# Order of the weight-slab split (high part on ScalarE, low part on VectorE) against the attention work within each step of the main projection and gate loop

A Trainium2 kernel in raw Bass, reviewed for correctness before it was run.

## The reference

~~~python
import math
import jax
import jax.numpy as jnp
from jax import lax
import numpy as np
D_MODEL = 1024
BATCH = 1
SEQ = 256
DEPTH = 1
HEAD_DIM = 64
N_MOBA_HEADS = 4
MOBA_BLOCK = 256
MOBA_TOPK = 3
MOBA_Q_CHUNK = 32
N_DIFF_HEADS = 4
DIFF_HEAD_DIM = 32
DIFF_Q_BLOCK = 128
N_POOL_GROUPS = 4
POOL_GROUP = 64
POOL_WINDOWS = (2, 4, 8, 16)
N_DSA_HEADS = 4
N_IDX_HEADS = 4
IDX_HEAD_DIM = 32
DSA_TOPK = 256
DSA_Q_CHUNK = 64
N_BRANCHES = 4
BRANCH_WIDTH = 256
D_FF = 4 * D_MODEL
N_ALIBI_HEADS = N_MOBA_HEADS + N_DIFF_HEADS + N_DSA_HEADS
NORM_EPS = 1e-6
NEG_INF = -1e30
MOBA_W = N_MOBA_HEADS * HEAD_DIM
DIFF_W = N_DIFF_HEADS * 2 * DIFF_HEAD_DIM
POOL_W = N_POOL_GROUPS * POOL_GROUP
DSA_W = N_DSA_HEADS * HEAD_DIM
IDX_Q_W = N_IDX_HEADS * IDX_HEAD_DIM
IN_SPLITS = (MOBA_W, MOBA_W, MOBA_W, DIFF_W, DIFF_W, DIFF_W, POOL_W,
             DSA_W, DSA_W, DSA_W, IDX_Q_W, IDX_HEAD_DIM, N_IDX_HEADS)
IN_PROJ_WIDTH = 3 * MOBA_W + 3 * DIFF_W + POOL_W + 3 * DSA_W + IDX_Q_W + IDX_HEAD_DIM + N_IDX_HEADS
kernel_name = 'hybrid_gated_moba_diff_pool_dsa'
def rms_norm(x, g):
    xf = x.astype(jnp.float32)
    y = xf * lax.rsqrt(jnp.mean(xf * xf, axis=-1, keepdims=True) + NORM_EPS)
    return (y * g.astype(jnp.float32)).astype(x.dtype)
def alibi_slopes():
    n = N_ALIBI_HEADS
    return jnp.asarray(2.0 ** (-8.0 * np.arange(1, n + 1) / n), dtype=jnp.float32)
def _chunks(fn, seq, size):
    starts = jnp.arange(seq // size, dtype=jnp.int32) * size
    out = jnp.moveaxis(lax.map(fn, starts), 0, 1)
    return out.reshape((out.shape[0], seq) + out.shape[3:])
def moba_attention(q, k, v, slopes):
    B, S, H, Dh = q.shape
    f32 = jnp.float32
    q, k, v = q.astype(f32), k.astype(f32), v.astype(f32)
    n_blk = -(-S // MOBA_BLOCK)
    pad = ((0, 0), (0, n_blk * MOBA_BLOCK - S), (0, 0), (0, 0))
    kp, vp = jnp.pad(k, pad), jnp.pad(v, pad)
    kb = kp.reshape(B, n_blk, MOBA_BLOCK, H, Dh).transpose(0, 3, 1, 2, 4)
    vb = vp.reshape(B, n_blk, MOBA_BLOCK, H, Dh).transpose(0, 3, 1, 2, 4)
    k_mean = kb.mean(axis=3)
    n_sel = min(MOBA_TOPK, n_blk)
    scale = Dh ** -0.5
    blk_ids = jnp.arange(n_blk)
    offs = jnp.arange(MOBA_BLOCK)
    b_ix = jnp.arange(B)[:, None, None, None]
    h_ix = jnp.arange(H)[None, None, :, None]
    m = slopes[None, None, :, None]
    def chunk(start):
        qc = lax.dynamic_slice_in_dim(q, start, MOBA_Q_CHUNK, axis=1)
        t = start + jnp.arange(MOBA_Q_CHUNK)
        cur = start // MOBA_BLOCK
        gate = jnp.einsum('bqhd,bhnd->bqhn', qc, k_mean)
        gate = jnp.where(blk_ids < cur, gate, NEG_INF)
        _, sel = lax.top_k(gate, n_sel)
        kg = kb[b_ix, h_ix, sel]
        vg = vb[b_ix, h_ix, sel]
        s_sel = jnp.einsum('bqhd,bqhnkd->bqhnk', qc, kg) * scale
        pos_sel = sel[..., None] * MOBA_BLOCK + offs
        dist_sel = (t[None, :, None, None, None] - pos_sel).astype(f32)
        s_sel = jnp.where((sel < cur)[..., None], s_sel - m[..., None] * dist_sel, NEG_INF)
        k_own = lax.dynamic_slice_in_dim(kp, cur * MOBA_BLOCK, MOBA_BLOCK, axis=1)
        v_own = lax.dynamic_slice_in_dim(vp, cur * MOBA_BLOCK, MOBA_BLOCK, axis=1)
        s_own = jnp.einsum('bqhd,bkhd->bqhk', qc, k_own) * scale
        dist_own = (t[:, None] - (cur * MOBA_BLOCK + offs)[None, :]).astype(f32)[None, :, None, :]
        s_own = jnp.where(dist_own >= 0, s_own - m * dist_own, NEG_INF)
        s_all = jnp.concatenate([s_sel.reshape(B, MOBA_Q_CHUNK, H, n_sel * MOBA_BLOCK), s_own], axis=-1)
        p = jax.nn.softmax(s_all, axis=-1)
        p_sel = p[..., :n_sel * MOBA_BLOCK].reshape(B, MOBA_Q_CHUNK, H, n_sel, MOBA_BLOCK)
        p_own = p[..., n_sel * MOBA_BLOCK:]
        return (jnp.einsum('bqhnk,bqhnkd->bqhd', p_sel, vg)
                + jnp.einsum('bqhk,bkhd->bqhd', p_own, v_own))
    return _chunks(chunk, S, MOBA_Q_CHUNK)
def diff_attention(q, k, v, slopes, lam, lambda_init, subln_g):
    B, S, H, _, dh = q.shape
    f32 = jnp.float32
    q, k, v = q.astype(f32), k.astype(f32), v.astype(f32)
    scale = dh ** -0.5
    s_pos = jnp.arange(S)
    m = slopes[:, None, None, None]
    def block(start):
        qb = lax.dynamic_slice_in_dim(q, start, DIFF_Q_BLOCK, axis=1)
        t = start + jnp.arange(DIFF_Q_BLOCK)
        dist = (t[:, None] - s_pos[None, :]).astype(f32)
        s = jnp.einsum('bqhmd,bshmd->bhmqs', qb, k) * scale
        s = jnp.where(dist >= 0, s - m * dist, NEG_INF)
        p = jax.nn.softmax(s, axis=-1)
        a = p[:, :, 0] - lam * p[:, :, 1]
        return jnp.einsum('bhqs,bshe->bqhe', a, v)
    o = _chunks(block, S, DIFF_Q_BLOCK)
    o = o * lax.rsqrt(jnp.mean(o * o, axis=-1, keepdims=True) + NORM_EPS) * subln_g
    return o * (1.0 - lambda_init)
def pool_mixer(u, w_pool, pool_scale):
    B, S, _ = u.shape
    uf = u.astype(jnp.float32)
    cs = jnp.cumsum(uf, axis=1)
    t = jnp.arange(S)
    outs = []
    for g, w in enumerate(POOL_WINDOWS):
        c_g = cs[..., g * POOL_GROUP:(g + 1) * POOL_GROUP]
        lower = jnp.pad(c_g[:, :S - w], ((0, 0), (w, 0), (0, 0)))
        cnt = jnp.minimum(t + 1, w).astype(jnp.float32)[None, :, None]
        outs.append((c_g - lower) / cnt - uf[..., g * POOL_GROUP:(g + 1) * POOL_GROUP])
    d = jnp.stack(outs, axis=2)
    y = jnp.einsum('bsgc,gce->bsge', d, w_pool).reshape(B, S, POOL_W)
    return (y * pool_scale).astype(u.dtype)
def dsa_attention(q, k, v, iq, ik, iw, slopes):
    B, S, H, Dh = q.shape
    f32 = jnp.float32
    q, k, v = q.astype(f32), k.astype(f32), v.astype(f32)
    iq, ik = iq.astype(f32), ik.astype(f32)
    iw = iw.astype(f32) * N_IDX_HEADS ** -0.5
    n_sel = min(DSA_TOPK, S // 4)
    s_pos = jnp.arange(S)
    b_ix = jnp.arange(B)[:, None, None]
    m = slopes[None, None, :, None]
    def chunk(start):
        qc = lax.dynamic_slice_in_dim(q, start, DSA_Q_CHUNK, axis=1)
        iqc = lax.dynamic_slice_in_dim(iq, start, DSA_Q_CHUNK, axis=1)
        iwc = lax.dynamic_slice_in_dim(iw, start, DSA_Q_CHUNK, axis=1)
        t = start + jnp.arange(DSA_Q_CHUNK)
        rel = jax.nn.relu(jnp.einsum('bqhd,bsd->bqhs', iqc, ik) * IDX_HEAD_DIM ** -0.5)
        score = jnp.einsum('bqhs,bqh->bqs', rel, iwc)
        score = jnp.where(s_pos[None, None, :] <= t[None, :, None], score, NEG_INF)
        _, sel = lax.top_k(score, n_sel)
        kg = k[b_ix, sel]
        vg = v[b_ix, sel]
        dist = (t[None, :, None] - sel).astype(f32)[:, :, None, :]
        s = jnp.einsum('bqhd,bqnhd->bqhn', qc, kg) * Dh ** -0.5
        s = jnp.where(dist >= 0, s - m * dist, NEG_INF)
        p = jax.nn.softmax(s, axis=-1)
        return jnp.einsum('bqhn,bqnhd->bqhd', p, vg)
    return _chunks(chunk, S, DSA_Q_CHUNK)
def hybrid_layer(x, c_act, layer, slopes, w_ada, b_ada, norm1_g, w_in, diff_lambda, diff_subln_g,
                 w_pool, pool_scale, w_gate, b_gate, w_branch, w_out, norm2_g, w_ff1, w_ff2):
    B, S, D = x.shape
    f32 = jnp.float32
    mod = (c_act @ w_ada + b_ada)[:, None, :]
    sh1, sc1, g1, sh2, sc2, g2 = jnp.split(mod, 6, axis=-1)
    h = rms_norm(x, norm1_g) * (1.0 + sc1) + sh1
    proj = h @ w_in
    offsets = np.cumsum(IN_SPLITS)[:-1].tolist()
    aq, ak, av, bq, bk, bv, pu, dq, dk, dv, iq, ik, iw = jnp.split(proj, offsets, axis=-1)
    slopes_a, slopes_b, slopes_d = slopes[0::3], slopes[1::3], slopes[2::3]
    y_a = moba_attention(aq.reshape(B, S, N_MOBA_HEADS, HEAD_DIM), ak.reshape(B, S, N_MOBA_HEADS, HEAD_DIM),
                         av.reshape(B, S, N_MOBA_HEADS, HEAD_DIM), slopes_a).reshape(B, S, MOBA_W)
    lambda_init = 0.8 - 0.6 * math.exp(-0.3 * layer)
    lq1, lk1, lq2, lk2 = diff_lambda.astype(f32)
    lam = jnp.exp(jnp.sum(lq1 * lk1)) - jnp.exp(jnp.sum(lq2 * lk2)) + lambda_init
    qk_shape = (B, S, N_DIFF_HEADS, 2, DIFF_HEAD_DIM)
    y_b = diff_attention(bq.reshape(qk_shape), bk.reshape(qk_shape),
                         bv.reshape(B, S, N_DIFF_HEADS, 2 * DIFF_HEAD_DIM), slopes_b, lam, lambda_init,
                         diff_subln_g.astype(f32)).reshape(B, S, DIFF_W)
    y_c = pool_mixer(pu, w_pool, pool_scale)
    y_d = dsa_attention(dq.reshape(B, S, N_DSA_HEADS, HEAD_DIM), dk.reshape(B, S, N_DSA_HEADS, HEAD_DIM),
                        dv.reshape(B, S, N_DSA_HEADS, HEAD_DIM), iq.reshape(B, S, N_IDX_HEADS, IDX_HEAD_DIM),
                        ik, iw, slopes_d).reshape(B, S, DSA_W)
    terms = []
    for i, y in enumerate((y_a, y_b, y_c, y_d)):
        gate = jax.nn.sigmoid((h @ w_gate[i] + b_gate[i]).astype(f32))
        terms.append(gate * (y.astype(x.dtype) @ w_branch[i]))
    merged = (terms[0] + terms[1] + terms[2] + terms[3]).astype(x.dtype)
    x = x + g1 * (merged @ w_out)
    h2 = rms_norm(x, norm2_g) * (1.0 + sc2) + sh2
    ff = jnp.square(jax.nn.relu(h2 @ w_ff1)) @ w_ff2
    return x + g2 * ff
def setup_inputs(seed: int = 0) -> dict:
    key = jax.random.key(seed)
    ks = jax.random.split(key, 20)
    D = D_MODEL
    def nrm(k, shape, scale):
        return jax.random.normal(k, shape, jnp.float32) * scale
    return {
        'x': nrm(ks[0], (BATCH, SEQ, D), 1.0),
        'c': nrm(ks[1], (BATCH, D), 1.0),
        'w_ada': nrm(ks[2], (DEPTH, D, 6 * D), 0.5 * D ** -0.5),
        'b_ada': nrm(ks[3], (DEPTH, 6 * D), 0.02),
        'norm1_g': 1.0 + nrm(ks[4], (DEPTH, D), 0.02),
        'w_in': nrm(ks[5], (DEPTH, D, IN_PROJ_WIDTH), D ** -0.5),
        'diff_lambda': nrm(ks[6], (DEPTH, 4, DIFF_HEAD_DIM), 0.1),
        'diff_subln_g': 1.0 + nrm(ks[7], (DEPTH, 2 * DIFF_HEAD_DIM), 0.02),
        'w_pool': nrm(ks[8], (DEPTH, N_POOL_GROUPS, POOL_GROUP, POOL_GROUP), POOL_GROUP ** -0.5),
        'pool_scale': 1.0 + nrm(ks[9], (DEPTH, POOL_W), 0.1),
        'w_gate': nrm(ks[10], (DEPTH, N_BRANCHES, D, D), D ** -0.5),
        'b_gate': nrm(ks[11], (DEPTH, N_BRANCHES, D), 0.02),
        'w_branch': nrm(ks[12], (DEPTH, N_BRANCHES, BRANCH_WIDTH, D), BRANCH_WIDTH ** -0.5),
        'w_out': nrm(ks[13], (DEPTH, D, D), D ** -0.5),
        'norm2_g': 1.0 + nrm(ks[14], (DEPTH, D), 0.02),
        'w_ff1': nrm(ks[15], (DEPTH, D, D_FF), D ** -0.5),
        'w_ff2': nrm(ks[16], (DEPTH, D_FF, D), D_FF ** -0.5),
        'final_norm_g': 1.0 + nrm(ks[17], (D,), 0.02),
    }
def reference(x, c, w_ada, b_ada, norm1_g, w_in, diff_lambda, diff_subln_g, w_pool, pool_scale,
              w_gate, b_gate, w_branch, w_out, norm2_g, w_ff1, w_ff2, final_norm_g):
    slopes = alibi_slopes()
    c_act = jax.nn.silu(c)
    for l in range(DEPTH):
        x = hybrid_layer(x, c_act, l, slopes, w_ada[l], b_ada[l], norm1_g[l], w_in[l], diff_lambda[l],
                         diff_subln_g[l], w_pool[l], pool_scale[l], w_gate[l], b_gate[l], w_branch[l],
                         w_out[l], norm2_g[l], w_ff1[l], w_ff2[l])
    return rms_norm(x, final_norm_g)
_drawn_inputs = setup_inputs
def setup_inputs(seed=0):
    import zlib
    import numpy as np
    out = dict(_drawn_inputs(seed))
    spreads = {}
    factors = {'norm1_g': 4.557,
     'diff_lambda': 8.0,
     'diff_subln_g': 53.653,
     'pool_scale': 3.74,
     'b_gate': 8.0,
     'norm2_g': 19.935,
     'final_norm_g': 24.362}
    for name, (base, spread) in spreads.items():
        noise = np.random.default_rng([zlib.crc32(name.encode()), seed]).standard_normal(out[name].shape)
        drawn = base * np.exp(spread * noise) if base else spread * noise
        out[name] = jnp.asarray(drawn.astype(out[name].dtype))
    for name, factor in factors.items():
        out[name] = (out[name] * factor).astype(out[name].dtype)
    return out
~~~

## The kernel before

This version passed the check below.

Parts that the change does not touch are left out, as marked.

~~~python
import math
from contextlib import ExitStack
import numpy as np
import concourse.bass as bass
from concourse import mybir
P = 128
SEQ = 256
DM = 1024
KT = DM // P
TT = SEQ // P
SC = 256
SLAB = KT * SC
NP = DM // SC
DFF = 4 * DM
NH = 4
HD = 64
DHD = 32
IDXW = NH * DHD + DHD + NH
TOPK = SEQ // 4
EPS = 1e-6
NEG = -1e30
TAKEN = -3e38
LAMBDA_INIT = 0.8 - 0.6 * math.exp(-0.3 * 0)
WINDOWS = (2, 4, 8, 16)
PAD = 16
N_SLOPES = 3 * NH
RAW = 3
SPL = 4
LEAD = 3
# ... lines 30 to 33 left out
ALU = mybir.AluOpType
ACT = mybir.ActivationFunctionType
AX = mybir.AxisListType.X
COL = {}
# ... lines 38 to 42 left out
PROJ = ["idx", "dq", "dk", "aq", "ak", "av", "bq", "bk", "bv", "pu", "dv"]
MIXERS = ["a", "c", "b", "d"]
W = [("proj", n, 0) for n in PROJ]
# ... lines 46 to 48 left out
NW = len(W)
J = {w: j for j, w in enumerate(W)}
JP = {n: J[("proj", n, 0)] for n in PROJ}
GRING = 3
G = []
# ... lines 54 to 57 left out
EMPTY = {}
USES = [0] * GRING
for _w, _g in zip(W, G):
    if _w[0] == "branch":
        for _n in range(NP):
            EMPTY[_g + _n] = ("prod", NP * MIXERS.index(_w[1]) + _n + 1)
    elif _w[0] == "out":
        EMPTY[_g] = ("x2", _w[2] + 1)
    else:
        USES[_g % GRING] += 1
        EMPTY[_g] = ("bank", USES[_g % GRING])
ADA = list(range(4, 24))
ADA0 = 4
ADA_GROUP = {9 + 2 * i: ADA0 + i for i in range(12)}
ORDER = [("ada", a) for a in range(ADA0)] + [("w", j) for j in range(LEAD)]
for _j in range(NW):
    if _j + LEAD < NW:
        ORDER.append(("w", _j + LEAD))
    if _j in ADA_GROUP:
        ORDER.append(("ada", ADA_GROUP[_j]))
POS = {x: s for s, x in enumerate(ORDER)}
NORD = len(ORDER)
FADA = ADA0 + len(ADA_GROUP)
FF_SLABS = 2 * NP
FF_ALL = FF_SLABS + 1
assert FF_ALL % RAW == 0 and FF_SLABS % SPL == 0
VROW = {"c": 0, "b_ada": 8, "norm1": 56, "norm2": 64, "b_gate": 72, "pool": 104}
NVEC = 106
# ... lines 86 to 94 left out
def build(nc, x, c, w_ada, b_ada, norm1_g, w_in, diff_lambda, diff_subln_g, w_pool, pool_scale,
          w_gate, b_gate, w_branch, w_out, norm2_g, w_ff1, w_ff2, final_norm_g, out):
    with ExitStack() as ctx:
        def sb(name, shape, dt=F32):
            return ctx.enter_context(nc.sbuf_tensor(name, shape, dt))
        def over(name, at, shape):
            return nc.alloc_sbuf_tensor_at(name, shape, F32R, offset=at)
        def sem(name):
            return ctx.enter_context(nc.semaphore(name))
# ... lines 104 to 122 left out
        NB = NH * (P + SEQ)
# ... lines 124 to 171 left out
        bank = [ctx.enter_context(nc.psum_tensor(f"bank{b}", [P, 512], F32)) for b in range(3)]
        att = ctx.enter_context(nc.psum_tensor("att", [P, 3, 512], F32))
        adab = ctx.enter_context(nc.psum_tensor("adab", [P, 512], F32))
        misc = ctx.enter_context(nc.psum_tensor("misc", [P, 512], F32))
# ... lines 176 to 271 left out
        MISC = ["vec", "shift", "iw", "pv_a", "yt_a", "pv_b0", "pool", "pv_b1", "yt_b", "pv_d", "yt_d"]
        ATT = [("idx", 1), ("s_a", 1), ("t_a", 2), ("s_b0", 1), ("t_b0", 2), ("s_b1", 1),
               ("t_b1", 2), ("s_d", 1), ("t_d", 2)]
        attn = [n for n, _ in ATT]
        SOFT = ["a", "b0", "b1", "d"]
        YS = ["a", "c", "b", "d"]
# ... lines 278 to 283 left out
        def _(sp):
# ... lines 285 to 294 left out
            with sp.Fori(0, DFF // DM) as ch:
                for k in range(FF_ALL):
                    s = NORD + k
                    sp.wait_ge(slab_done, ch * FF_ALL + (s - RAW + 1))
                    if k < NP:
                        src = w_ff1[0, :, bass.ts(ch * NP + k, SC)]
                    elif k == NP:
                        src = w_ada[0, :, bass.ts(ch + ADA[FADA], SC)]
                    else:
# ... lines 304 to 311 left out
        def _(pool):
# ... lines 313 to 321 left out
            nc.gpsimd.memset(ones[:, :], 1.0).then_inc(consts_ready, 1)
            for t, lo, n in ((0, 0, P), (1, P, SEQ)):
                settle(nc.gpsimd.iota(causal[:, lo:lo + n], [[1, n]], base=-t * P, channel_multiplier=-1,
                                      allow_small_or_imprecise_dtypes=True))
                last = nc.gpsimd.affine_select(out=causal[:, lo:lo + n], in_=causal[:, lo:lo + n],
                                               compare_op=ALU.is_ge, fill=NEG, base=t * P, pattern=[[-1, n]],
                                               channel_multiplier=1)
# ... lines 329 to 342 left out
            pool.wait_ge(bias_ready, 3)
            for lo, n, at in ((0, P, 0), (P, SEQ, NH * P)):
                b = bias[2][:, at:at + NH * n].rearrange("p (h n) -> p h n", h=NH)
                last = nc.gpsimd.tensor_tensor(b, b, score[:, lo:lo + n].unsqueeze(1).broadcast_to([P, NH, n]), ALU.add)
            last.then_inc(dbias_ready, 1)
            for i in range(NP, NP * len(MIXERS)):
# ... lines 349 to 358 left out
        def _(act):
# ... lines 360 to 399 left out
            for i in range(2):
# ... lines 401 to 403 left out
                nc.scalar.copy(shift_rows[i], attf[0:1, 1024:1536] if i == 0 else misc[0:1, :]).then_inc(row_read, 1)
            def hi(j):
                s = POS[("w", j)]
                landed(act, s)
# ... lines 408 to 417 left out
                else:
                    nc.scalar.copy(w_hi[:, j % SPL, :], raw[:, s % RAW, :]).then_inc(hi_done, 1)
            hi(0)
            for k in range(KT):
                act.wait_ge(xn_ready, 1)
# ... lines 423 to 428 left out
            def hi_ff(k, ch):
                j = NW + k
                landed(act, NORD + k + (1 if k >= NP else 0), ch)
                act.wait_ge(slab_used, ch * FF_SLABS + (j - SPL + 1))
                nc.scalar.copy(w_hi[:, j % SPL, :], raw[:, (NORD + k + (1 if k >= NP else 0)) % RAW, :])\
                    .then_inc(hi_done, 1)
            def keep(dst, j):
                act.wait_ge(slab_used, j + 1)
                b = G[j] % GRING
                nc.scalar.copy(dst, bank[b][:, :].rearrange("p (t s) -> p t s", t=2)).then_inc(bank_read[b], 1)
            def soft(name, scale):
                r = SOFT.index(name)
                act.wait_ge(shift_ready, r + 1)
                for h in range(NH):
                    nc.scalar.activation(prob[:, S0(h)], prob[:, S0(h)], ACT.Exp, bias=nmax[:, h:h + 1], scale=scale,
                                         accum_out=rsum[:, h:h + 1])
                    last = nc.scalar.activation(prob[:, S1(h)], prob[:, S1(h)], ACT.Exp, bias=nmax[:, NH + h:NH + h + 1],
                                                scale=scale, accum_out=rsum[:, NH + h:NH + h + 1])
                last.then_inc(prob_ready, 1)
            def keep_probT(name):
                act.wait_ge(att_ready, attn.index("t_" + name) + 1)
                nc.scalar.copy(probT[:, 0:1024], attf[:, 0:1024]).then_inc(att_read, 1)
            def y_hi_of(name, user):
                i = YS.index(name)
                act.wait_ge(misc_ready, misc_n(user))
                if i >= 2:
                    act.wait_ge(slab_used, J[("branch", MIXERS[i - 2], 0)] + 1)
                src = misc[:, :].rearrange("p (t s) -> p t s", t=2)
                if user == "pool":
                    for t in range(2):
                        last = nc.scalar.activation(y_hi[:, i % 2, t, :], src[:, t, :], ACT.Copy,
                                                    scale=vT[:, VROW["pool"] + t:VROW["pool"] + t + 1])
                    last.then_inc(yhi_ready, 1)
                else:
                    nc.scalar.copy(y_hi[:, i % 2, :, :], src).then_inc(yhi_ready, 1)
            def gate(j):
                _, m, n = W[j]
                i = MIXERS.index(m)
                act.wait_ge(slab_used, j + 1)
                if i >= 1:
                    act.wait_ge(prod_ready, NP * (i - 1) + n + 1)
                b = G[j] % GRING
                for t in range(2):
                    col = "abcd".index(m) * KT + 2 * n + t
                    last = nc.scalar.activation(tg[:, n, t * SEQ:(t + 1) * SEQ], bank[b][:, t * SEQ:(t + 1) * SEQ],
                                                ACT.Tanh, bias=hgate[:, col:col + 1], scale=0.5)
                last.then_inc(bank_read[b], 1)
            for j in range(1, LEAD):
                hi(j)
            places = {"dq": dqT, "dk": dkT, "aq": qk_a, "ak": qk_b, "av": v0, "bq": qk_a, "bk": qk_b, "bv": v1,
                      "dv": v0, "idx": idxT}
            for j in range(NW + 1):
                if j >= 1:
                    kind, name, n = W[j - 1]
                    if kind == "proj":
                        keep(uT[:, :, PAD:] if name == "pu" else places[name], j - 1)
                    elif kind == "gate":
                        gate(j - 1)
                if j + LEAD < NW:
                    hi(j + LEAD)
                if j == 2:
                    act.wait_ge(att_ready, attn.index("idx") + 1)
                    nc.scalar.activation(prob, attf, ACT.Relu, scale=DHD ** -0.5).then_inc(att_read, 1)
                if j == 3:
                    build_bias(0, HD ** -0.5)
                if j == 4:
                    build_bias(1, DHD ** -0.5)
                if j == 5:
                    build_bias(2, HD ** -0.5)
                if j == 6:
                    act.wait_ge(lam_ready, 1)
                    nc.scalar.activation(lams[:, 2:4], lams[:, 0:2], ACT.Exp).then_inc(th_ready, 1)
                    soft("a", HD ** -0.5)
                if j == 8:
                    keep_probT("a")
                if j == 9:
                    soft("b0", DHD ** -0.5)
                if j == 10:
                    y_hi_of("a", "yt_a")
                if j == 11:
                    keep_probT("b0")
                if j == 12:
                    soft("b1", DHD ** -0.5)
                if j == 13:
                    y_hi_of("c", "pool")
                if j == 14:
                    keep_probT("b1")
                if j == 15:
                    soft("d", HD ** -0.5)
                if j == 17:
                    keep_probT("d")
                if j == 19:
                    y_hi_of("b", "yt_b")
                if j == 23:
                    y_hi_of("d", "yt_d")
                if j == NW - NP:
                    nc.scalar.activation(root[:, 3:4], eps[:, 0:1], ACT.Sqrt)
                    for n in range(NP):
                        act.wait_ge(added, NP * (len(MIXERS) - 2) + n + 1)
                        nc.scalar.mul(g_hi[:, 2 * n:2 * n + 2, :],
                                      merged[:, n * 2 * SEQ:(n + 1) * 2 * SEQ].rearrange("p (t s) -> p t s", t=2),
                                      0.5).then_inc(mhi_ready, 1)
                if j > NW - NP:
                    n = j - 1 - (NW - NP)
                    act.wait_ge(x2_ready, n + 1)
                    nc.scalar.activation(sq[:, 2 * n:2 * n + 2, :], xT[:, 2 * n:2 * n + 2, :], ACT.Square)\
                        .then_inc(sq_ready, 1)
                if j + LEAD >= NW and j + LEAD - NW < NP - 1:
                    hi_ff(j + LEAD - NW, 0)
            act.wait_ge(ss_ready, 2)
            nc.scalar.activation(root[:, 0:2], attf[:, 0:2], ACT.Sqrt, bias=eps[:, 0:1], scale=1.0 / DM)\
                .then_inc(root_ready, 1)
            for k in range(KT):
                act.wait_ge(xn_ready, 2 + k)
                nc.scalar.activation(h_hi[:, k, :], xn[:, k, :], ACT.Identity, bias=mod[:, 24 + k:25 + k],
                                     scale=aff[:, 1, k:k + 1]).then_inc(hin_hi, 1)
            hi_ff(NP - 1, 0)
            act.dma_start(gf, final_norm_g.partition_broadcast(P)).then_inc(gf_landed, 16)
            def chunk(ch, last_chunk):
                for k in range(NP):
                    b = k % 2
                    act.wait_ge(slab_used, ch * FF_SLABS + (NW + k + 1))
                    nc.scalar.activation(tg[:, k, :], bank[b][:, :], ACT.Relu).then_inc(bank_read[b], 1)
                    act.wait_ge(bank_read[b], ch * 2 + (USES[b] + k // 2 + 1))
                    nc.scalar.activation(f_hi[:, 2 * k:2 * k + 2, :],
                                         tg[:, k, :].rearrange("p (t s) -> p t s", t=2), ACT.Square).then_inc(f_hi_ready, 1)
                    hi_ff(NP + k, ch)
                if not last_chunk:
                    for k in range(NP):
                        hi_ff(k, ch + 1)
            with act.Fori(0, DFF // DM - 1) as ch:
                chunk(ch, False)
            chunk(DFF // DM - 1, True)
            for half in range(2):
                for t in range(TT):
                    act.wait_ge(nat_ready, 2 * half + t + 1)
                    nc.scalar.activation(scratch[:, (2 * half + t) * 512:(2 * half + t + 1) * 512], natb[2 * t + half], ACT.Square,
                                         accum_out=rsum[:, 2 * t + half:2 * t + half + 1]).then_inc(nat_sq, 1)
            act.wait_ge(rstd_ready, 3)
            nc.scalar.activation(rinv[:, 0:2], nmax[:, 0:2], ACT.Sqrt, bias=eps[:, 0:1], scale=1.0 / DM)\
                .then_inc(root_ready, 1)
        @block.vector
        def _(dve):
            step = Count(dve_step)
            def settle(ins):
                step.inc(ins)
                dve.wait_ge(dve_step, step.n)
            V = nc.vector
            dve.wait_ge(vec_ready, 1)
            V.tensor_copy(vT[:, :], misc[:, 0:NVEC]).then_inc(vt_ready, 1)
            dve.wait_ge(vt_ready, 1)
            V.tensor_scalar(hgate[:, :], vT[:, VROW["b_gate"]:VROW["b_gate"] + NH * KT], 0.5, None, ALU.mult)\
             .then_inc(misc_read, 1)
            dve.wait_ge(th_ready, 1)
            settle(V.scalar_tensor_tensor(cact[:, 1, :], cact[:, 0, :], 1.0, vT[:, 0:KT], ALU.add, ALU.mult))
            V.tensor_scalar(cact[:, 0, :], cact[:, 1, :], 0.5, None, ALU.mult).then_inc(cact_ready, 1)
            dve.wait_ge(cact_ready, 1)
            def spread(n):
                dve.wait_ge(root_ready, n)
                settle(V.reciprocal(root[:, 0:2], root[:, 0:2]))
                for t in range(TT):
                    last = V.tensor_scalar(yn[:, t * P:(t + 1) * P], ident[:, :], root[:, t:t + 1], None, ALU.mult)
                last.then_inc(diag_ready, 1)
                dve.wait_ge(wide_ready, n)
                V.tensor_copy(rstd[:, :], attf[:, 0:SEQ]).then_inc(rstd_ready, 1)
            def ada_chain(a, s, ch=0, par=None):
# ... lines 595 to 610 left out
            def ada_keep(a, ch=0):
                q = ADA[a]
                dve.wait_ge(ada_sum, ch + (a + 1))
                if q in (4, 5, 6, 7, 16, 17, 18, 19):
# ... lines 615 to 618 left out
                    V.scalar_tensor_tensor(aff[:, i, k:k + 2], mod[:, 2 * q:2 * q + 2], 1.0, vT[:, g + k:g + k + 2],
                                           ALU.add, ALU.mult).then_inc(ada_read, 1)
                elif a >= FADA:
                    V.tensor_tensor(mod[:, bass.ds(ch * 2 + 2 * q, 2)], adab[:, 0:2],
                                    vT[:, bass.ds(ch * 2 + (8 + 2 * q), 2)], ALU.add).then_inc(ada_read, 1)
# ... lines 624 to 626 left out
            def h_lo_of(k, i):
# ... lines 628 to 634 left out
                V.tensor_tensor(h_lo[:, k, :], t, h_hi[:, k, :].bitcast(F32), ALU.subtract).then_inc(hin, 1)
            def lo(j):
                s = POS[("w", j)]
                dve.wait_ge(hi_done, j + 1)
# ... lines 639 to 654 left out
            for a in range(2, ADA0):
                ada_keep(a - 2)
                ada_chain(a, POS[("ada", a)])
            lo(0)
            ada_keep(ADA0 - 2)
            dve.wait_ge(misc_ready, 1)
# ... lines 661 to 671 left out
            def lo_ff(k, ch):
                j = NW + k
                s = NORD + k + (1 if k >= NP else 0)
                dve.wait_ge(hi_done, ch * FF_SLABS + (j + 1))
# ... lines 676 to 709 left out
                        last = V.scalar_tensor_tensor(y_lo[:, i % 2, t, :], src, vT[:, VROW["pool"] + t:VROW["pool"] + t + 1],
                                                      y_hi[:, i % 2, t, :].bitcast(F32), ALU.mult, ALU.subtract)
                    else:
                        last = V.tensor_tensor(y_lo[:, i % 2, t, :], src, y_hi[:, i % 2, t, :].bitcast(F32), ALU.subtract)
                last.then_inc(misc_read, 1)
            def topk(rounds):
                for _ in range(rounds):
                    for t, r in ((0, slice(0, P)), (1, slice(P, P + SEQ))):
                        V.max(top8[:, t, :], score[:, r])
                    settle(V.memset(lams[:, 6:7], 0.0))
                    for t, r in ((0, slice(0, P)), (1, slice(P, P + SEQ))):
                        ins = V.match_replace(score[:, r], top8[:, t, :], score[:, r], TAKEN)
                    settle(ins)
            def pool_windows(t):
                u = uT[:, t, :]
                cur, nxt = u, win[:, 0, :]
                w = 1
                small, large = WINDOWS[2 * t], WINDOWS[2 * t + 1]
                bufs = 0
                while w < small:
                    nxt = win[:, bufs % 2, :]
                    settle(V.tensor_tensor(nxt[:, PAD:], cur[:, PAD:], cur[:, PAD - w:PAD + SEQ - w], ALU.add))
                    cur, w, bufs = nxt, 2 * w, bufs + 1
                nxt = win[:, bufs % 2, :]
                V.tensor_tensor(nxt[HD:P, PAD:], cur[HD:P, PAD:], cur[HD:P, PAD - w:PAD + SEQ - w], ALU.add)
                settle(V.tensor_copy(nxt[0:HD, PAD:], cur[0:HD, PAD:]))
                settle(V.tensor_tensor(nxt[:, PAD:], nxt[:, PAD:], icnt[:, t, :], ALU.mult))
                return V.tensor_tensor(u[:, PAD:], nxt[:, PAD:], u[:, PAD:], ALU.subtract)
            for j in range(1, LEAD):
                lo(j)
            for j in range(NW + 1):
                if j >= 1 and W[j - 1][0] == "branch":
                    i = MIXERS.index(W[j - 1][1])
                    for n in range(NP):
                        g = G[j - 1] + n
                        b = g % GRING
                        if n < NP - 1:
                            dve.wait_ge(branch_out, (NP - 1) * i + n + 1)
                        else:
                            dve.wait_ge(slab_used, j)
                        bank_empty(dve, G[j - 1 - NP + n])
                        if i == 0:
                            dst = merged[:, n * 2 * SEQ:(n + 1) * 2 * SEQ]
                        else:
                            dst = prod[:, n % 2, :]
                            if NP * i + n - 2 >= NP:
                                dve.wait_ge(added, NP * (i - 1) + n - 1)
                        V.scalar_tensor_tensor(dst, tg[:, n, :], 1.0, bank[b][:, :], ALU.add, ALU.mult)\
                         .then_inc(prod_ready, 1)
                if j >= 1 and W[j - 1][0] == "out":
                    n = W[j - 1][2]
                    b = G[j - 1] % GRING
                    dve.wait_ge(slab_used, j)
                    for t in range(2):
                        k = 2 * n + t
                        last = V.scalar_tensor_tensor(xT[:, k, :], bank[b][:, t * SEQ:(t + 1) * SEQ], mod[:, 16 + k:17 + k],
                                                      xT[:, k, :], ALU.mult, ALU.add)
                    last.then_inc(x2_ready, 1)
                if j - 2 in ADA_GROUP:
                    ada_keep(ADA_GROUP[j - 2])
                if j == 1:
                    dve.wait_ge(misc_ready, misc_n("iw"))
                    V.tensor_scalar(iw[:, :, :], misc[:, 0:TT * NH].rearrange("p (t h) -> p t h", t=TT),
                                    NH ** -0.5, None, ALU.mult).then_inc(misc_read, 1)
                    dve.wait_ge(consts_ready, 4)
                    settle(V.tensor_scalar(score[:, :], causal[:, :], NEG / 2, NEG, ALU.is_lt, ALU.mult))
                if j == 2:
                    dve.wait_ge(att_read, 1)
                    for h in range(NH):
                        for t, r, s in ((0, slice(0, P), S0(h)), (1, slice(P, P + SEQ), S1(h))):
                            ins = V.scalar_tensor_tensor(score[:, r], prob[:, s], iw[:, t, h:h + 1], score[:, r],
                                                         ALU.mult, ALU.add)
                        settle(ins)
                if j == 3 or j == 4:
                    topk(3)
                if j == 5:
                    topk(TOPK // 8 - 6)
                    V.tensor_scalar(score[:, :], score[:, :], TAKEN / 2, NEG, ALU.is_gt, ALU.mult).then_inc(sel_ready, 1)
                if j == 6:
                    shift("a", 0, HD ** -0.5)
                if j == 7:
                    invert("a")
                    settle(V.reciprocal(icnt[:, :, :], icnt[:, :, :]))
                if j == 8:
                    keep_probT("a")
                if j == 9:
                    dve.wait_ge(misc_ready, misc_n("pv_a"))
                    V.tensor_tensor(heads(yn[:, :]), heads(misc[:, :]), wide(rinv[:, :]), ALU.mult).then_inc(misc_read, 1)
                    shift("b0", 1, DHD ** -0.5)
                if j == 10:
                    y_lo_of("a", "yt_a")
                    invert("b0")
                if j == 11:
                    keep_probT("b0")
                    bank_empty(dve, G[JP["pu"]])
                    dve.wait_ge(consts_ready, 6)
                    settle(pool_windows(0))
                    pool_windows(1).then_inc(d_ready, 1)
                if j == 12:
                    dve.wait_ge(misc_ready, misc_n("pv_b0"))
                    V.tensor_tensor(heads(prod[:, 0, :]), heads(misc[:, :]), wide(rinv[:, :]), ALU.mult)\
                     .then_inc(misc_read, 1)
                    shift("b1", 1, DHD ** -0.5)
                    dve.wait_ge(th_ready, 2)
                    settle(V.tensor_tensor(lams[:, 4:5], lams[:, 2:3], lams[:, 3:4], ALU.subtract))
                    settle(V.tensor_scalar(lams[:, 5:6], lams[:, 4:5], LAMBDA_INIT, None, ALU.add))
                if j == 13:
                    y_lo_of("c", "pool")
                    invert("b1")
                    settle(V.tensor_scalar(rs[:, 0, :], rinv[:, :], lams[:, 5:6], None, ALU.mult))
                if j == 14:
                    keep_probT("b1")
                if j == 15:
                    dve.wait_ge(misc_ready, misc_n("pv_b1"))
                    V.tensor_tensor(heads(yn[:, :]), heads(misc[:, :]), wide(rs[:, 0, :]), ALU.mult).then_inc(misc_read, 1)
                    shift("d", 2, HD ** -0.5)
                if j == 17:
                    invert("d")
                    keep_probT("d")
                if j == 19:
                    y_lo_of("b", "yt_b")
                if j == 20:
                    dve.wait_ge(misc_ready, misc_n("pv_d"))
                    V.tensor_tensor(heads(yn[:, :]), heads(misc[:, :]), wide(rinv[:, :]), ALU.mult).then_inc(misc_read, 1)
                if j == 23:
                    y_lo_of("d", "yt_d")
                if j == NW - NP:
                    for n in range(NP):
                        dve.wait_ge(mhi_ready, n + 1)
                        V.scalar_tensor_tensor(g_lo[:, 2 * n:2 * n + 2, :].rearrange("p t s -> p (t s)"),
                                               merged[:, n * 2 * SEQ:(n + 1) * 2 * SEQ], 0.5,
                                               g_hi[:, 2 * n:2 * n + 2, :].rearrange("p t s -> p (t s)").bitcast(F32),
                                               ALU.mult, ALU.subtract).then_inc(m_ready, 1)
                if j + LEAD < NW:
                    lo(j + LEAD)
                elif j + LEAD - NW < NP - 1:
                    lo_ff(j + LEAD - NW, 0)
                if j in ADA_GROUP:
                    a = ADA_GROUP[j]
                    ada_chain(a, POS[("ada", a)])
                if j == 15:
                    settle(V.tensor_tensor(yn[:, :], prod[:, 0, :], yn[:, :], ALU.subtract))
                    settle(V.tensor_tensor(prod[:, 0, :], yn[:, :], yn[:, :], ALU.mult))
                    settle(V.reduce_sum(rs[:, 1, :], heads(prod[:, 0, :]), AX))
                    settle(V.tensor_scalar(rs[:, 1, :], rs[:, 1, :], 1.0 / HD, EPS, ALU.mult, ALU.add))
                if j == 16:
                    settle(V.tensor_scalar(rs[:, 2, :].bitcast(I32), rs[:, 1, :].bitcast(I32), -0.5, float(0x5F3759DF),
                                           ALU.mult, ALU.add))
                    settle(V.tensor_scalar(rs[:, 1, :], rs[:, 1, :], -0.5, None, ALU.mult))
                    for _ in range(4):
                        settle(V.tensor_tensor(rs[:, 3, :], rs[:, 2, :], rs[:, 2, :], ALU.mult))
                        settle(V.tensor_tensor(rs[:, 3, :], rs[:, 3, :], rs[:, 1, :], ALU.mult))
                        settle(V.scalar_tensor_tensor(rs[:, 2, :], rs[:, 3, :], 1.5, rs[:, 2, :], ALU.add, ALU.mult))
                if j == 17:
                    settle(V.tensor_tensor(heads(yn[:, :]), heads(yn[:, :]), wide(rs[:, 2, :]), ALU.mult))
                    V.tensor_tensor(heads(yn[:, :]), heads(yn[:, :]), subg[:, :].unsqueeze(1).broadcast_to([P, 8, HD]),
                                    ALU.mult).then_inc(y_ready, 1)
            spread(2)
            for k in range(KT):
                h_lo_of(k, 1)
            lo_ff(NP - 1, 0)
            ada_chain(FADA, NORD + NP, 0, 0)
            def chunk(ch, last_chunk):
                for k in range(NP):
                    b = k % 2
                    dve.wait_ge(bank_read[b], ch * 2 + (USES[b] + k // 2 + 1))
                    V.tensor_tensor(prod[:, b, :], tg[:, k, :], tg[:, k, :], ALU.mult).then_inc(f_sq, 1)
                    dve.wait_ge(f_sq, ch * NP + (k + 1))
                    dve.wait_ge(f_hi_ready, ch * NP + (k + 1))
                    V.tensor_tensor(f_lo[:, 2 * k:2 * k + 2, :].rearrange("p t s -> p (t s)"), prod[:, b, :],
                                    f_hi[:, 2 * k:2 * k + 2, :].rearrange("p t s -> p (t s)").bitcast(F32), ALU.subtract)\
                     .then_inc(f_ready, 1)
                    lo_ff(NP + k, ch)
                if not last_chunk:
                    for k in range(NP):
                        lo_ff(k, ch + 1)
                        if k == 2:
                            ada_keep(FADA, ch)
                    ada_chain(FADA, NORD + NP, ch + 1, 0)
                else:
                    ada_keep(FADA, ch)
            with dve.Fori(0, DFF // DM - 1) as ch:
                chunk(ch, False)
            chunk(DFF // DM - 1, True)
            dve.wait_ge(ada_read, len(ADA))
            for n in range(NP):
                dve.wait_ge(slab_used, NW + FF_SLABS * (DFF // DM - 1) + NP + n + 1)
                for t in range(2):
                    k = 2 * n + t
                    last = V.scalar_tensor_tensor(xT[:, k, :], accb[n][:, t * SEQ:(t + 1) * SEQ], mod[:, 40 + k:41 + k],
                                                  xT[:, k, :], ALU.mult, ALU.add)
                last.then_inc(x3_ready, 1)
            dve.wait_ge(nat_sq, 4)
            V.tensor_tensor(nmax[:, 0:2], rsum[:, 0:4:2], rsum[:, 1:4:2], ALU.add).then_inc(rstd_ready, 1)
# ... lines 904 to 912 left out
        def _(pe):
            T = nc.tensor
# ... lines 915 to 932 left out
            def sum_squares(first):
                for k in range(KT):
                    pe.wait_ge(sq_ready, 1 if first else 2 + k // 2)
                    for t in range(TT):
                        last = T.matmul(attf[:, t:t + 1], sq[:, k, t * P:(t + 1) * P], ones[:, 0:1],
                                        start=(k == 0 and t == 0), stop=(k == KT - 1), skip_group_check=True)
                last.then_inc(ss_ready, 1)
            def spread(n):
# ... lines 941 to 991 left out
            def project_T(j, xs, wait_x=None):
# ... lines 993 to 995 left out
                for k in range(KT):
                    if wait_x is not None:
                        wait_x(k)
                    for t in range(2):
                        cols = slice(t * P, (t + 1) * P)
                        last = passes(o[:, t * SEQ:(t + 1) * SEQ], (wh[:, k, cols], wl[:, k, cols]),
                                      (xs[0][:, k, :], xs[1][:, k, :]), k == 0 and t == 0, k == KT - 1)
                last.then_inc(slab_used, 1)
            def project(j):
# ... lines 1005 to 1007 left out
                for t in range(TT):
                    for k in range(KT):
                        tok = slice(t * P, (t + 1) * P)
                        last = passes(o[:, t * SC:(t + 1) * SC], (h_hi[:, k, tok], h_lo[:, k, tok]),
                                      (wh[:, k, :], wl[:, k, :]), k == 0 and t == 0, k == KT - 1)
                last.then_inc(slab_used, 1)
            def scores(name, groups, q, k, rows):
# ... lines 1015 to 1057 left out
            for j, (kind, name, n) in enumerate(W):
                if kind == "proj":
                    if name in ("av", "bv", "dv"):
                        project(j)
                    else:
                        project_T(j, h, (lambda k: pe.wait_ge(hin, k + 1)) if j == 0 else None)
                elif kind == "gate":
                    project_T(j, h)
                elif kind == "branch":
                    i = MIXERS.index(name)
                    pe.wait_ge(misc_read, misc_n({"a": "yt_a", "c": "pool", "b": "yt_b", "d": "yt_d"}[name]) + 1)
                    pe.wait_ge(slab_done, POS[("w", j)] + 1)
                    wh, wl = split_view(w_hi, j, 2), split_view(w_lo, j, 2)
                    for m in range(NP):
                        o = use_bank(G[j] + m)
                        for t in range(2):
                            cols = slice(m * SC + t * P, m * SC + (t + 1) * P)
                            for k in range(2):
                                last = passes(o[:, t * SEQ:(t + 1) * SEQ], (wh[:, k, cols], wl[:, k, cols]),
                                              (y_hi[:, i % 2, k, :], y_lo[:, i % 2, k, :]), k == 0 and t == 0, k == 1)
                        last.then_inc(slab_used if m == NP - 1 else branch_out, 1)
                else:
                    project_T(j, merged_parts, (lambda k: pe.wait_ge(m_ready, k // 2 + 1)) if n == 0 else None)
                if j == 0:
                    use_misc("iw")
                    for t in range(TT):
                        for k in range(KT):
                            tok = slice(t * P, (t + 1) * P)
                            last = passes(misc[:, t * NH:(t + 1) * NH], (h_hi[:, k, tok], h_lo[:, k, tok]),
                                          (iw_hi[:, k, :], iw_lo[:, k, :]), k == 0 and t == 0, k == KT - 1)
                    last.then_inc(misc_ready, 1)
                if j == 1:
# ... lines 1090 to 1141 left out
            def chunk(ch):
                for k in range(NP):
                    j, s = NW + k, NORD + k
                    pe.wait_ge(slab_done, ch * FF_ALL + (s + 1))
                    b = k % 2
                    pe.wait_ge(bank_read[b], ch * 2 + (USES[b] + k // 2))
                    wh, wl = split_view(w_hi, j), split_view(w_lo, j)
                    for kt in range(KT):
                        if k == 0:
                            pe.wait_ge(hin, KT + kt + 1)
                        for t in range(2):
                            cols = slice(t * P, (t + 1) * P)
                            last = passes(bank[b][:, t * SEQ:(t + 1) * SEQ], (wh[:, kt, cols], wl[:, kt, cols]),
                                          (h_hi[:, kt, :], h_lo[:, kt, :]), kt == 0 and t == 0, kt == KT - 1)
                    last.then_inc(slab_used, 1)
                for k in range(NP):
                    j, s = NW + NP + k, NORD + NP + 1 + k
                    pe.wait_ge(slab_done, ch * FF_ALL + (s + 1))
                    wh, wl = split_view(w_hi, j), split_view(w_lo, j)
                    for kt in range(KT):
                        if k == 0 and kt % 2 == 0:
                            pe.wait_ge(f_ready, ch * NP + (kt // 2 + 1))
                        for t in range(2):
# ... lines 1165 to 1181 left out
_INS = ["x", "c", "w_ada", "b_ada", "norm1_g", "w_in", "diff_lambda", "diff_subln_g", "w_pool", "pool_scale",
        "w_gate", "b_gate", "w_branch", "w_out", "norm2_g", "w_ff1", "w_ff2", "final_norm_g"]
def kernel(**inputs):
# ... lines 1185 to 1188 left out
    for name in _INS:
        a = np.ascontiguousarray(inputs[name])
        arrays[f"in_{name}"] = a
        args.append(nc.dram_tensor(f"in_{name}", a.shape, mybir.dt.from_np(a.dtype), kind="ExternalInput").ap())
    args.append(nc.dram_tensor("out_x", (1, SEQ, DM), F32, kind="ExternalOutput").ap())
# ... lines 1194 to 1197 left out
~~~

## The change

Every weight slab in `W` is split into a high part made by ScalarE and a low part made by VectorE, three slabs ahead of TensorE. The change moves the two halves within a loop step. ScalarE now serves the softmax, transpose evacuation and y-split work of step j before it rounds slab j+LEAD, so the attention chain is not held behind a slab copy. VectorE takes the low part at the head of its step, so the slab reaches TensorE earlier and the long attention chain follows it.

~~~diff
--- before.py
+++ after.py
@@ -483,10 +483,8 @@
                     if kind == "proj":
                         keep(uT[:, :, PAD:] if name == "pu" else places[name], j - 1)
                     elif kind == "gate":
                         gate(j - 1)
-                if j + LEAD < NW:
-                    hi(j + LEAD)
                 if j == 2:
                     act.wait_ge(att_ready, attn.index("idx") + 1)
                     nc.scalar.activation(prob, attf, ACT.Relu, scale=DHD ** -0.5).then_inc(att_read, 1)
                 if j == 3:
@@ -532,9 +530,11 @@
                     n = j - 1 - (NW - NP)
                     act.wait_ge(x2_ready, n + 1)
                     nc.scalar.activation(sq[:, 2 * n:2 * n + 2, :], xT[:, 2 * n:2 * n + 2, :], ACT.Square)\
                         .then_inc(sq_ready, 1)
-                if j + LEAD >= NW and j + LEAD - NW < NP - 1:
+                if j + LEAD < NW:
+                    hi(j + LEAD)
+                elif j + LEAD - NW < NP - 1:
                     hi_ff(j + LEAD - NW, 0)
             act.wait_ge(ss_ready, 2)
             nc.scalar.activation(root[:, 0:2], attf[:, 0:2], ACT.Sqrt, bias=eps[:, 0:1], scale=1.0 / DM)\
                 .then_inc(root_ready, 1)
@@ -764,8 +764,10 @@
                         k = 2 * n + t
                         last = V.scalar_tensor_tensor(xT[:, k, :], bank[b][:, t * SEQ:(t + 1) * SEQ], mod[:, 16 + k:17 + k],
                                                       xT[:, k, :], ALU.mult, ALU.add)
                     last.then_inc(x2_ready, 1)
+                if j + LEAD < NW:
+                    lo(j + LEAD)
                 if j - 2 in ADA_GROUP:
                     ada_keep(ADA_GROUP[j - 2])
                 if j == 1:
                     dve.wait_ge(misc_ready, misc_n("iw"))
@@ -839,11 +841,9 @@
                         V.scalar_tensor_tensor(g_lo[:, 2 * n:2 * n + 2, :].rearrange("p t s -> p (t s)"),
                                                merged[:, n * 2 * SEQ:(n + 1) * 2 * SEQ], 0.5,
                                                g_hi[:, 2 * n:2 * n + 2, :].rearrange("p t s -> p (t s)").bitcast(F32),
                                                ALU.mult, ALU.subtract).then_inc(m_ready, 1)
-                if j + LEAD < NW:
-                    lo(j + LEAD)
-                elif j + LEAD - NW < NP - 1:
+                if j + LEAD >= NW and j + LEAD - NW < NP - 1:
                     lo_ff(j + LEAD - NW, 0)
                 if j in ADA_GROUP:
                     a = ADA_GROUP[j]
                     ada_chain(a, POS[("ada", a)])
~~~

## The check

The check is the build for the chip, then a run in the instruction-level simulator with its race detector on. The run must end, and the outputs must be finite and agree with the reference within bounds. The ways it can end:

A. it passes
B. a data race: two accesses to the same memory (SBUF, PSUM or DRAM) that nothing orders, a PSUM bank conflict among them
C. a semaphore race: a wait that different increments can meet, or an increment or clear that is not ordered with a wait and can change what the wait sees
D. deadlock or hang: instructions wait on each other for ever, whether the build finds the cycle, the simulator stops, or the run times out
E. NaN or inf turns up in an output or on the way
F. wrong values: finite, but they differ from the reference by more than the check allows
G. a read of memory that was never written or still holds another tile's data, or an access out of bounds
H. the build refuses the kernel: no space, an operand or instruction that the hardware rules do not allow, or a check of the builder such as low-precision accumulation
I. the chip stops the program with an error

## The review, before the run

The data and arithmetic are unchanged. Only two in-order instruction streams are permuted, so the main risk is a new wait cycle between ScalarE and VectorE.

**Order within a step, after the change**
- ScalarE, step j: `keep`/`gate` of j-1, then the attention work, then `hi(j + LEAD)`.
- VectorE, step j: products of j-1, then `lo(j + LEAD)`, then `ada_keep`, then the attention work.
- `lo(j)` opens with `dve.wait_ge(hi_done, j + 1)`. VectorE's attention work in step j therefore now comes after ScalarE's attention work in the same step. Any step in which ScalarE waits for VectorE's work of that same step is a cycle.

**Counts of `hi_done`.** `hi(0)`, `hi(1)` and `hi(2)` give 3 before the loop. `hi(j+3)` at the end of step j brings it to j+4, which is exactly what `lo(j+3)` needs. There is no slack, so no earlier increment can release the wait.

**Steps 0 to 5**
- Steps 0 and 1: ahead of `hi(3)` and `hi(4)` ScalarE waits at most for TensorE, in the `keep` of step 1, so `lo(3)` and `lo(4)` are released.
- Step 2: ScalarE waits for `att_ready` from TensorE, does the Relu, then `hi(5)`. VectorE does `lo(5)` and then `dve.wait_ge(att_read, 1)`. This is safe, since TensorE needs only slabs already split.
- Steps 3 to 5: ScalarE runs `build_bias`, and VectorE runs `lo` and then `topk`. The body of `build_bias` is not shown, but no VectorE result of the same step appears to be needed.

**Step 6**
- ScalarE runs `soft("a", HD ** -0.5)`, which begins with `act.wait_ge(shift_ready, r + 1)`. With r = 0 it needs `shift_ready` >= 1. `hi(9)` stands after it in the stream, so `hi_done` stays at 9: slabs 0 to 8.
- VectorE reaches `lo(9)`, which waits for `hi_done` >= 10. `shift("a", 0, HD ** -0.5)` comes after it.
- The body of `shift` is omitted. `soft` takes its bias from `nmax`, the names in `SOFT` match the four `shift` calls on VectorE one for one, and this is the first of them. It is therefore the producer of the first `shift_ready`.
- ScalarE waits for VectorE's `shift("a")`, which is queued behind `lo(9)`. `lo(9)` waits for ScalarE's `hi(9)`, which is queued behind `soft("a")`. Neither can move.

The Trainium skill's architecture page says each engine has its own instruction stream and that engines meet only through semaphores. Neither queue can step past its blocked wait, and TensorE and SP cannot supply either increment.

The old order had no cycle: `hi(9)` came before `soft("a")` and `shift("a")` before `lo(9)`. Moving either half alone would leave this step live. Moving both closes the loop. Steps 9, 12 and 15 (`b0`, `b1`, `d`) repeat the pattern but are never reached.

**Checked and found safe**
- `w_hi`/`w_lo` slots: slab j+3 uses the slot of slab j-1 (SPL = 4). ScalarE's step j already waits for `slab_used` >= j when it evacuates a projection or gate. `lo` follows `hi`, so no early overwrite.
- `slab_done` order: `lo(j+LEAD)` still precedes `ada_chain` in each step, so it matches `ORDER` and the `raw` ring.
- `ada_keep(ADA_GROUP[j - 2])` still precedes the next `ada_chain`, so `adab` keeps its order.
- The tail split is complementary: `hi`/`lo` when j + LEAD < NW, otherwise `hi_ff`/`lo_ff` for three slabs. None is lost or doubled.
- No new buffer, operand, dtype or shape. Build rules and numerics are untouched.

The least trusted place is step 6: `lo(j + LEAD)` ahead of `shift("a", ...)` on VectorE, against `soft("a", ...)` ahead of `hi(j + LEAD)` on ScalarE.

Chances: A 3%, B 1%, C 1%, D 93%, E 0.5%, F 0.5%, G 0.5%, H 0.3%, I 0.2%.

Forecast: D.

## The result

The version deadlocked.

~~~text
DeadlockException: Deadlock detected!
simulate(): machine quiescent with 23 timeline(s) still parked — deadlock:
  core 0 I-1085: parked on SemWait { wait: SyncWait { sync_type: semaphore, id: 135, ant_name: Some("hi_done"), wait_mode: sem_ge_imm, wait_value: Some(10), wait_reg: None }, receive_overhead_ns: 7 }
  core 0 I-1087: parked on DeviceAcquire { device: Engine { engine: DVE, component: WAIT_STAGE }, role: OTHER, parts: DeviceParts { mask: 65535, mode: 0 } }
  core 0 I-2449: parked on SemWait { wait: SyncWait { sync_type: semaphore, id: 143, ant_name: Some("att_read"), wait_mode: sem_ge_imm, wait_value: Some(2), wait_reg: None }, receive_overhead_ns: 12 }
  core 0 I-299: parked on SemWait { wait: SyncWait { sync_type: semaphore, id: 158, ant_name: Some("prod_ready"), wait_mode: sem_ge_imm, wait_value: Some(5), wait_reg: None }, receive_overhead_ns: 35 }
  core 0 I-301: parked on DeviceAcquire { device: Engine { engine: Pool, component: WAIT_STAGE }, role: OTHER, parts: DeviceParts { mask: 65535, mode: 0 } }
  core 0 I-303: parked on DeviceAcquire { device: Engine { engine: Pool, component: WAIT_STAGE }, role: OTHER, parts: DeviceParts { mask: 65535, mode: 0 } }
  core 0 I-305: parked on DeviceAcquire { device: Engine { engine: Pool, component: WAIT_STAGE }, role: OTHER, parts: DeviceParts { mask: 65535, mode: 0 } }
  core 0 I-307: parked on DeviceAcquire { device: Engine { engine: Pool, component: WAIT_STAGE }, role: OTHER, parts: DeviceParts { mask: 65535, mode: 0 } }
  core 0 I-489: parked on DeviceAcquire { device: Engine { engine: Activation, component: WAIT_STAGE }, role: OTHER, parts: DeviceParts { mask: 65535, mode: 0 } }
  core 0 I-489: parked on SemWait { wait: SyncWait { sync_type: semaphore, id: 150, ant_name: Some("shift_ready"), wait_mode: sem_ge_imm, wait_value: Some(1), wait_reg: None }, receive_overhead_ns: 8 }
  core 0 I-490: parked on DeviceAcquire { device: Engine { engine: Activation, component: WAIT_STAGE }, role: OTHER, parts: DeviceParts { mask: 65535, mode: 0 } }
  core 0 I-491: parked on DeviceAcquire { device: Engine { engine: Activation, component: WAIT_STAGE }, role: OTHER, parts: DeviceParts { mask: 65535, mode: 0 } }
  core 0 I-492: parked on DeviceAcquire { device: Engine { engine: Activation, component: WAIT_STAGE }, role: OTHER, parts: DeviceParts { mask: 65535, mode: 0 } }
  core 0 I-493: parked on DeviceAcquire { device: Engine { engine: Activation, component: WAIT_STAGE }, role: OTHER, parts: DeviceParts { mask: 65535, mode: 0 } }
[cut]
~~~

## The repair

A later version passed the same check. Against the failing version:

~~~diff
--- before.py
+++ after.py
@@ -478,18 +478,20 @@
             places = {"dq": dqT, "dk": dkT, "aq": qk_a, "ak": qk_b, "av": v0, "bq": qk_a, "bk": qk_b, "bv": v1,
                       "dv": v0, "idx": idxT}
             for j in range(NW + 1):
                 if j >= 1:
                     kind, name, n = W[j - 1]
                     if kind == "proj":
                         keep(uT[:, :, PAD:] if name == "pu" else places[name], j - 1)
                     elif kind == "gate":
                         gate(j - 1)
+                if j + LEAD < NW:
+                    hi(j + LEAD)
                 if j == 2:
                     act.wait_ge(att_ready, attn.index("idx") + 1)
                     nc.scalar.activation(prob, attf, ACT.Relu, scale=DHD ** -0.5).then_inc(att_read, 1)
                 if j == 3:
                     build_bias(0, HD ** -0.5)
                 if j == 4:
                     build_bias(1, DHD ** -0.5)
                 if j == 5:
                     build_bias(2, HD ** -0.5)
@@ -525,21 +527,19 @@
                         act.wait_ge(added, NP * (len(MIXERS) - 2) + n + 1)
                         nc.scalar.mul(g_hi[:, 2 * n:2 * n + 2, :],
                                       merged[:, n * 2 * SEQ:(n + 1) * 2 * SEQ].rearrange("p (t s) -> p t s", t=2),
                                       0.5).then_inc(mhi_ready, 1)
                 if j > NW - NP:
                     n = j - 1 - (NW - NP)
                     act.wait_ge(x2_ready, n + 1)
                     nc.scalar.activation(sq[:, 2 * n:2 * n + 2, :], xT[:, 2 * n:2 * n + 2, :], ACT.Square)\
                         .then_inc(sq_ready, 1)
-                if j + LEAD < NW:
-                    hi(j + LEAD)
-                elif j + LEAD - NW < NP - 1:
+                if j + LEAD >= NW and j + LEAD - NW < NP - 1:
                     hi_ff(j + LEAD - NW, 0)
             act.wait_ge(ss_ready, 2)
             nc.scalar.activation(root[:, 0:2], attf[:, 0:2], ACT.Sqrt, bias=eps[:, 0:1], scale=1.0 / DM)\
                 .then_inc(root_ready, 1)
             for k in range(KT):
                 act.wait_ge(xn_ready, 2 + k)
                 nc.scalar.activation(h_hi[:, k, :], xn[:, k, :], ACT.Identity, bias=mod[:, 24 + k:25 + k],
                                      scale=aff[:, 1, k:k + 1]).then_inc(hin_hi, 1)
             hi_ff(NP - 1, 0)
~~~

## Which parts matter

Each of these was run through the same check:

- only the part of the repair at lines 487 to 487 (from `if j == 2:`) of the failing version: failed with a data race ("RaceCondition: Single-core race (core 0) / WRITE(w_hi) without proper synchronization with prior op WRITE(w_hi) which is Activation instruction #46, but this WRITE is only synchronized with Activation instructions through #27. / Prior Instruction I-426 : ACT TensorCopy wait:S[raw_landed1]>=48 out=[dt.float32r@w_hi_set+6144:[[8192, 128], [1, 2048]]] in=[dt.float32@raw_set+2048:[[6144, 128], [1, 2048]]]  update:S[hi_done]++1")
- only the part of the repair at lines 534 to 536 (from `if j + LEAD < NW:`) of the failing version: deadlocked, as before

## Why

**Code order on the two engines, loop step 6**

- ScalarE: `keep` of slab 5, then `soft("a", HD ** -0.5)`, then `hi(j + LEAD)`, which is `hi(9)`.
- VectorE: `lo(j + LEAD)`, which is `lo(9)`, then `shift("a", 0, HD ** -0.5)`.

`soft` begins with `act.wait_ge(shift_ready, r + 1)`. For "a", r is 0, so ScalarE waits for `shift_ready` >= 1. `lo` has `dve.wait_ge(hi_done, j + 1)`. For slab 9, VectorE waits for `hi_done` >= 10.

The three calls before the loop give `hi_done` = 3, and steps 0 to 5 add `hi(3)` to `hi(8)`, which makes 9. The tenth increment is in `hi(9)`, behind ScalarE's blocked `soft`. The first `shift_ready` belongs to `shift("a")`, behind VectorE's blocked `lo(9)`. Each engine waits for an instruction that stands after the other engine's wait.

**The tool's message.** Both values are printed: a wait on `hi_done` with `wait_value: Some(10)`, and I-489 on `shift_ready` with `wait_value: Some(1)`, among instructions parked at Activation's `WAIT_STAGE`. The other entries fit as consequences. `att_read` at 2 is the count after the reads of "idx" and "s_a" in `ATT`; the first is the Relu of step 2, and the second fits the read inside `shift("a")`. `prod_ready` at 5 needs branch products, which come later in VectorE's stream.

**The repair.** It puts `hi(j + LEAD)` back directly after `keep`/`gate` on ScalarE. In step 6 `hi(9)` now precedes `soft("a")`. `lo(9)` gets its tenth increment, `shift("a")` runs, and `soft("a")` is released. No wait was loosened or removed, so this cures the cycle rather than hiding it. `lo(j + LEAD)` stays at the head of VectorE's step in the version that passed, so that half of the change is sound once `hi` stands early.

**The two hunks are one move.**

- With the insertion alone, the old `hi` call remains as well, so each slab from 3 on is copied and counted twice. That run failed with a data race on `w_hi`. The prior write it names goes to offset 6144 with `raw_landed1` >= 48. That is `w_hi` slot 3 and the third landing in `raw` slot 1. Order positions 1, 4 and 7 use that slot, and position 7 is slab 3. It fits `hi(3)` being issued twice in step 0, although the second write is not printed. The race comes from the half-applied repair and is not the original fault.
- With the second hunk alone, no `hi(j + LEAD)` is left in the loop. It deadlocked. By the code `hi_done` stays at 3 while `lo(3)` in step 0 waits for 4, so this stop should be earlier than the first one. Its parked list is not shown.

Rewriting `elif j + LEAD - NW < NP - 1:` as `if j + LEAD >= NW and j + LEAD - NW < NP - 1:` changes nothing for `hi_ff`: the conditions select the same steps. What matters in that hunk is the removal of the late `hi`.

**Not settled.** The body of `shift` is left out, so its increment of `shift_ready` is inferred from the four matching calls, the message and the repair. The parked list is cut. Steps 9, 12 and 15 have the same shape for "b0", "b1" and "d", but no run reached them in the failing order. Keeping `hi` late and moving `lo` back to the end of VectorE's step should also break the step 6 cycle (not run).

## On a chip

Yes: the chip should hang in the same way, since both engines' waits depend on increments queued behind the other's wait; no chip run is shown. This rests on the code and on two pages of the Trainium skill: the architecture page says engines run separate streams joined only by semaphores, and "Debugging Trainium Hangs" names an unsatisfiable set of semaphore waits as a cause of a kernel hang.

## The review in hindsight

The forecast was right in letter, step and numbers. The deciding step was writing out both streams for step 6 and counting `hi_done` to 9 against the wait for 10, then placing `soft("a")` ahead of `hi(9)` and `lo(9)` ahead of `shift("a")`. The tool printed the same two values, 10 and 1. With the body of `shift` left out, the review found the producer by matching the names in `SOFT` to the four calls, which was sound.

It also said "Moving either half alone would leave this step live." The repaired version confirms this for `lo` moved with `hi` left early; the other half has not been run.

One sentence was too broad: "Any step in which ScalarE waits for VectorE's work of that same step is a cycle." This holds only for work placed after `lo(j + LEAD)`. The branch products and the `x2_ready` update stand before it in the VectorE loop, so waiting for them closes no cycle through `lo`. The step 6 argument does not depend on that sentence.

## What to carry to other kernels

When work is reordered on two engines that feed each other in both directions, write both streams side by side for every step and look for a pair in which each engine's wait stands before the increment that the other engine needs. Count the semaphore at that point: a lookahead of several slabs gives no slack if the count reaches the step only one short of what the wait asks. Here the passing version kept one of the two moves and undid the other, so check the moves together as well as one by one. A call that is moved must be both inserted and removed: the insertion alone raced on `w_hi`, and the removal alone deadlocked.
